# A change to a kernel

A Trainium2 kernel in raw Bass. Each change is traced through the code before it is run; then its result is given, and at the end why.

## The inputs

From the reference program:

~~~python
D_MODEL = 1024
BATCH = 1
SEQ = 512
DEPTH = 2
CHUNK = 64
LEFT_CHUNKS = 8
BAND_CHUNKS = LEFT_CHUNKS + 1
N_HEADS = 16
HEAD_DIM = D_MODEL // N_HEADS
REL_CLIP = 128
LRU_WIDTH = ((4 * D_MODEL // 3 + 127) // 128) * 128
N_LRU_BLOCKS = 16
LRU_BLOCK = LRU_WIDTH // N_LRU_BLOCKS
LRU_C = 8.0
CONV_WIDTH = 4
D_FF = 4 * D_MODEL
N_A_LAYERS = DEPTH // 2
N_B_LAYERS = DEPTH - N_A_LAYERS
EPS = 1e-6
PLE_DIM = 256
HEAD_DIM_2 = 64
DA_HEADS = 4
DA_V = 2 * HEAD_DIM_2
DA_QK = DA_HEADS * 2 * HEAD_DIM_2
DA_WIDTH = DA_HEADS * DA_V
MLA_HEADS = 8
MLA_NOPE = 64
MLA_ROPE = 32
MLA_V = 64
MLA_Q_RANK = 256
MLA_KV_RANK = 128
MLA_WIDTH = MLA_HEADS * MLA_V
SW_HEADS = 8
SW_KV_HEADS = 2
SW_GROUP = SW_HEADS // SW_KV_HEADS
SW_WINDOW = 128
SW_WIDTH = SW_HEADS * HEAD_DIM_2
N_BRANCHES = 3
REL_BUCKETS = 32
REL_MAX_DIST = 128
BIAS_HEADS = DA_HEADS + SW_HEADS
Q_BLOCK = 128
ROPE_THETA = 10000.0
NEG = -1e30
IN_TOTAL = sum(IN_SIZES)
_drawn_inputs = setup_inputs
def setup_inputs(seed=0):
    out = dict(first_inputs(seed))
    for name, value in second_inputs(seed + 1).items():
        if name != "x":
            out[name + "_2"] = value
    return out
def setup_inputs(seed=0):
    import zlib
    import numpy as np
    out = dict(_drawn_inputs(seed))
    spreads = {}
    factors = {'lru_gate_a_b': 8.0,
     'lru_gate_x_b': 8.0,
     'kv_norm_g': 5.972,
     'kv_ada_b': 7.373,
     'k_norm_g': 8.0,
     'q_norm_g': 8.0,
     'rel_bias': 3.472,
     'rel_bias_2': 2.78,
     'da_lambda_2': 4.979,
     'da_subln_2': 18.399,
     'mla_q_norm_2': 8.0,
     'mla_kv_norm_2': 3.44,
     'sw_sinks_2': 35.405,
     'norm_post_2': 3.658}
    for name, (base, spread) in spreads.items():
        noise = np.random.default_rng([zlib.crc32(name.encode()), seed]).standard_normal(out[name].shape)
        drawn = base * np.exp(spread * noise) if base else spread * noise
        out[name] = __import__('jax').numpy.asarray(drawn.astype(out[name].dtype))
    for name, factor in factors.items():
        out[name] = (out[name] * factor).astype(out[name].dtype)
    return out
~~~

## The kernel

This version passes the check below. Parts that the changes do not touch are left out, as marked.

~~~python
from contextlib import ExitStack, contextmanager
import math
import numpy as np
import concourse.bass as bass
from concourse import mybir
F32 = mybir.dt.float32
F32R = mybir.dt.float32r
I32 = mybir.dt.int32
ALU = mybir.AluOpType
ACT = mybir.ActivationFunctionType
AX = mybir.AxisListType.X
P = 128
T = 512
D = 1024
KD = D // P
NT = T // P
W = 1408
KW = W // P
# ... lines 19 to 27 left out
IN_OFF = dict(zip("aq ak av az bq bkv bkr bz cq ck cv cz g".split(),
# ... lines 29 to 68 left out
    def done(self, ins, ev):
        ins.then_inc(self.sem, 1)
        if self.in_loop is None:
            self.total += 1
        else:
            self.local += 1
        self.plan["events"][ev] = (self.name, self.total + self.local, self.in_loop)
def build(nc, io, plan, counted):
    ctx = ExitStack()
    with ctx:
# ... lines 79 to 84 left out
        bh, bl = sb("bh", [P, KW, T], F32R), sb("bl", [P, KW, T], F32R)
# ... lines 86 to 98 left out
        ps = [ctx.enter_context(nc.psum_tensor(f"ps{b}", [P, T], F32)) for b in range(8)]
# ... lines 100 to 132 left out
        def program(L):
# ... lines 134 to 140 left out
            def need(ev, it=None):
                who, value, in_loop = counted["events"].get(ev, ("dve", 1, None))
                if in_loop is not None:
                    value = value + (L.i if it is None else it) * counted["per_iteration"][in_loop]
                e.wait_ge(sems[who], value)
# ... lines 146 to 149 left out
            def split(u0, it, q):
                p, k = place(u0, it, q)
                if act:
                    e.wait_ge(s_raw[p], 16 * (k + 1))
                    e.wait_ge(s_unit, 2 * k + p - 1)
                    e.activation(wh[p][:], raw[p][:], ACT.Copy).then_inc(s_hi, 1)
                if dve:
                    e.wait_ge(s_hi, 2 * k + p + 1)
                    e.tensor_tensor(wl[p][:], raw[p][:], wh[p][:].bitcast(F32), ALU.subtract)\
                     .then_inc(s_lo, 1)
# ... lines 160 to 239 left out
            def put(s, k, src, hi, lo):
                if act:
# ... lines 242 to 244 left out
                    done(e.activation(hi, src, ACT.Copy), f"{s}hi{k}")
# ... lines 246 to 248 left out
            def put_all(s, n, make, src, shift, hi, lo):
                for k in range(n + 1):
# ... lines 251 to 256 left out
                    if act and k < n:
# ... lines 258 to 260 left out
                        else:
                            i = e.activation(hi[:, k, :], src(k), ACT.Copy)
# ... lines 263 to 302 left out
            def idle_passes(k, bank=5):
                def run():
                    if pe:
                        for _ in range(k):
                            e.matmul(ps[bank][:], bh[:, 0, 0:P], bh[:, 1, :], start=True, stop=True)
# ... lines 308 to 357 left out
            def normed_tile(s, k, src, gain, shift, hi, y):
                if dve:
                    done(e.scalar_tensor_tensor(y(k), src(k), gain(k), ps[7][:], ALU.mult, ALU.mult), f"{s}y{k}")
                if act:
# ... lines 362 to 364 left out
                    else:
                        i = e.activation(hi[:, k, :], y(k), ACT.Copy)
# ... lines 367 to 398 left out
            def split_first(u, s, q):
                p, k = place(u, 0, 0)
                if act:
                    e.wait_ge(s_raw[p], 16 * (k + 1))
                    need(f"{s}half{q}")
                    done(e.activation(wh[p][:, 0:4, :], raw[p][:, 0:4, :], ACT.Copy), f"{s}wh{q}")
# ... lines 405 to 407 left out
            def split_second(u):
                p, k = place(u, 0, 0)
                if act:
                    e.wait_ge(s_unit, u - 1)
                    e.activation(wh[p][:, 4:8, :], raw[p][:, 4:8, :], ACT.Copy).then_inc(s_hi, 1)
# ... lines 413 to 425 left out
            def ahead(s, m, gain, hi, lo):
                if act:
                    done(e.activation(hi[:, m, :], hk(m), ACT.Copy, scale=gain(m)), f"{s}ahi{m}")
# ... lines 429 to 484 left out
            if dve:
                done(e.memset(bh[:, 0:2, :].bitcast(F32), 0.0), "i_zero")
# ... lines 487 to 549 left out
            if act:
                for q in range(2):
                    e.wait_ge(s_raw[q], 16)
                    e.activation(wh[q][:], raw[q][:], ACT.Copy).then_inc(s_hi, 1)
# ... lines 554 to 561 left out
            for k in range(KD):
# ... lines 563 to 569 left out
                if act:
# ... lines 571 to 586 left out
                    done(e.activation(xh[:, k, :], bT[:, k, :], ACT.Copy), f"n0hi{k}")
# ... lines 588 to 610 left out
            def conv_of(j, n):
# ... lines 612 to 616 left out
                else:
                    split(n + 2, 0, 0)
                if act:
                    done(e.activation(bD[:, j, :], ps[bk][:], ACT.Identity, scale=v("conv_w", j + 3 * KW),
                                      bias=v("conv_b", j)), f"A{j}c0")
                if dve:
                    need(f"A{j}c0")
                    for k in range(1, 4):
                        i = e.scalar_tensor_tensor(bD[:, j, k:T], ps[bk][:, 0:T - k], v("conv_w", j + (3 - k) * KW),
                                                   bD[:, j, k:T], ALU.mult, ALU.add)
                        if k < 4 - 1:
                            done(i, f"A{j}c{k}")
                            need(f"A{j}c{k}")
                        else:
                            i.then_inc(s_bank[bk], 1)
            def gelu_of(j, n):
# ... lines 633 to 637 left out
                else:
                    split(n + 2, 0, 0)
                early_dots(j, 0)
                if act:
                    if j:
                        e.wait_ge(s_bank[3 - b0], BK[3 - b0] + 1)
                    done(e.activation(x2, ps[bk][:], ACT.Square, scale=math.sqrt(0.044715)), f"A{j}sq")
                    e.wait_ge(s_bank[b0], BK[b0] + 2)
                    done(e.activation(bh[:, j, :], bD[:, j, :], ACT.Copy), f"A{j}hi")
                if dve:
                    need(f"A{j}sq")
                    done(e.scalar_tensor_tensor(x2, x2, 1.0, ps[bk][:], ALU.add, ALU.mult), f"A{j}in")
                    need(f"A{j}hi")
                    done(e.tensor_tensor(bl[:, j, :], bD[:, j, :], bh[:, j, :].bitcast(F32), ALU.subtract), f"A{j}lo")
                if act:
                    need(f"A{j}in")
                    done(e.activation(x2, x2, ACT.Tanh, scale=math.sqrt(2 / math.pi)), f"A{j}th")
                if dve:
                    need(f"A{j}th")
                    e.scalar_tensor_tensor(bC[:, j, :], x2, 1.0, ps[bk][:], ALU.add, ALU.mult).then_inc(s_bank[bk], 1)
            def gates_in(m, n):
                ba, bx = 4 + m % 2, 6 + m % 2
                if pe:
                    need(f"A{min(m + 1, KW - 1)}lo")
                ks = lru_tiles(m)
                unit_pe(n, 0, 0, [(bk, BK[bk], [3 * g + k - m + 1 for k in ks], ks, (bh, bl))
# ... lines 664 to 666 left out
                split(n + 2, 0, 0)
# ... lines 668 to 702 left out
            def rounded(m):
                if act:
                    need(f"Y{m}y")
                    done(e.activation(bh[:, m, :], bC[:, m, :], ACT.Copy), f"Y{m}hi")
                if dve:
                    need(f"Y{m}hi")
                    done(e.tensor_tensor(bl[:, m, :], bC[:, m, :], bh[:, m, :].bitcast(F32), ALU.subtract), f"Y{m}lo")
# ... lines 710 to 779 left out
            for j in range(KW):
                if pe:
                    p, k = place(u0, 0, j)
                    e.wait_ge(s_lo, 2 * k + p + 1)
                    for blk in range(UB):
# ... lines 785 to 790 left out
                        mm = mm3(ps[bk][:], p, blk, bh[:, kt, :], bl[:, kt, :], kt == 0, kt == KW - 1)
# ... lines 792 to 808 left out
                if not (dve and j == KW - 1):
                    split(u0 + 2, 0, j)
# ... lines 811 to 841 left out
            def mlp(s, g2, ada0, nxt, between, early=None):
# ... lines 843 to 846 left out
                for c in range(N_FF):
                    for n in range(2 * KD):
# ... lines 849 to 857 left out
                        elif not up:
                            unit_pe(u0, 0, i, [(bk, used, *FULL, (bh, bl))], before=by_tile(ev) if n == KD else None)
# ... lines 860 to 878 left out
                        elif up:
                            split(u0 + 2, 0, i)
                        elif act and not end:
                            split(u0 + 2, 0, i)
                        if up:
                            if act:
# ... lines 885 to 890 left out
                                done(e.activation(bh[:, n, :], bS[:, 2 + q, :], ACT.Copy), f"{ev}hi{n}")
# ... lines 892 to 907 left out
                        if not up and ((dve and (early or i < 2 * KD * N_FF - 1)) or (act and end)):
                            split(u0 + 2, 0, i)
                        if not end:
                            dots()
                        if dve and up:
                            need(f"{ev}hi{n}")
                            done(e.tensor_tensor(bl[:, n, :], bS[:, 2 + q, :], bh[:, n, :].bitcast(F32), ALU.subtract), f"{ev}lo{n}")
# ... lines 915 to 919 left out
            def norm_mod(s, n, src_cols, gain, region, fresh=None):
                sh, sc = src_cols
                mod_gain(s, n, sc, gain)
                if fresh is None:
                    rstd_of(s, KD, D, bTk, (idle_passes(3), idle_passes(4)), lambda: split(U[0] + 1, 0, 0))
# ... lines 925 to 929 left out
            def copy_out(bank, used, dst):
                if act:
                    e.activation(dst, ps[bank][:], ACT.Copy).then_inc(s_bank[bank], 1)
# ... lines 933 to 944 left out
            def pair_steps(s, steps, sc, pt):
# ... lines 946 to 984 left out
                def turned(n, m):
                    if act:
                        if n >= 2:
                            need(f"{s}{n - 2}pv")
                        if whole(n):
                            if m:
                                need(f"{s}{n}t1")
                                done(e.activation(pt(n, 0)[:, 0:2 * steps[n]["nk"]], ps[4 + n % 2][:, 0:2 * steps[n]["nk"]], ACT.Copy), f"{s}{n}pt1")
                        else:
                            need(f"{s}{n}t{m}")
                            done(e.activation(pt(n, m)[:, 0:steps[n]["nk"]], ps[4 + m][:, 0:steps[n]["nk"]], ACT.Copy), f"{s}{n}pt{m}")
                def values(n):
                    st = steps[n]
                    if pe:
# ... lines 999 to 1007 left out
                        done(mm, f"{s}{n}pv")
                def inverses(t):
                    c = 8 * (t % 2)
                    if dve:
                        need(f"{s}{NT * t + NT - 1}ex1")
                        if t >= 2:
                            need(f"{s}{t - 2}spread")
                        done(e.reciprocal(crow[:, RI + c:RI + c + 8], crow[:, RS + c:RS + c + 8]), f"{s}{t}ri")
                return scores, maximum, exponential, turn, turned, values, inverses
            def spread(s, t, bank):
                need(f"{s}{t}ri")
                for i in range(NT):
                    for m in range(2):
                        c = RI + 8 * (t % 2) + 2 * i + m
                        mm = e.matmul(ps[bank][HD * m:HD * m + HD, P * i:P * i + P], crow[:, c:c + 1].to_broadcast([P, HD]), ident,
                                      start=True, stop=True)
                done(mm, f"{s}{t}spread")
# ... lines 1025 to 1041 left out
            def query_norm(k):
                if dve and k >= 3:
                    need(f"Qlo{k - 3}")
                normed_tile("Q", k, hk, q_gain, q_shift, bh, q_y)
                if k:
                    put_lo("Q", k - 1, q_y, q_shift, bh, bl)
# ... lines 1048 to 1052 left out
                    done(e.matmul(ps[4 + j % 2][:], ones64, squares(j), start=True, stop=True), f"K{j}sum")
                if act:
                    need(f"K{j}sum")
                    done(e.activation(roots(j), ps[4 + j % 2][:], ACT.Sqrt, scale=1.0 / HD, bias=v("eps")), f"K{j}root")
            def query_sums(j):
                r = crow[:, 512 + 8 * j:520 + 8 * j]
                if pe:
                    e.wait_ge(s_bank[j % 4], BK[j % 4] + 1)
                    need(f"QP{j - 2}root" if j > 1 else f"K{6 + j}root")
                    for t in range(NT):
                        mm = e.matmul(ps[4 + j % 2][:, 2 * t:2 * t + 2], squares(j)[:, P * t:P * t + P], cst[:, 2, 0:P:HD],
                                      start=True, stop=True)
                    done(mm, f"QP{j}sum")
                if act:
                    need(f"QP{j}sum")
                    done(e.activation(r, ps[4 + j % 2][:, 0:2 * NT], ACT.Sqrt, scale=1.0 / HD, bias=v("eps")), f"QP{j}root")
                if dve:
                    need(f"QP{j}root")
                    done(e.reciprocal(r, r), f"QP{j}r")
            for q in range(2):
                split_first(u0 + 2 + q, "KV", q)
            for j in range(KD):
                bk = j % 4
                if j == 0:
                    first_pair(u0, BK, "KV", xh, xl)
                elif j in (2, 3):
                    after_pair(u0 + j, bk, BK[bk], "KV", j % 2, xh, xl)
                elif j > 1:
                    unit_pe(u0, 0, j, [(bk, BK[bk], *FULL, (xh, xl))])
                if act:
                    unit_read(u0, 0, j)
                if j < 2:
                    split_second(u0 + 2 + j)
                else:
                    split(u0 + 2, 0, j)
                if act:
                    done(e.activation(bC[:, j, :], ps[bk][:], ACT.Copy), f"K{j}out")
                    if j > 1:
                        need(f"K{j - 2}sum")
                    e.activation(squares(j), ps[bk][:], ACT.Square).then_inc(s_bank[bk], 1)
                BK[bk] += 1
                if j > 1:
                    for m in (0, 1) if j == 2 else (j - 1,):
                        head_sums(m)
                if j % 2:
                    query_norm(j - 1)
                    query_norm(j)
                elif j:
                    key_scale(j // 2 - 1)
            put_lo("Q", KD - 1, q_y, q_shift, bh, bl)
            U[0] += KD
            u0 = U[0]
            for j in range(KD):
                bk = j % 4
                unit_pe(u0, 0, j, [(bk, BK[bk], *FULL, (bh, bl))], before=by_tile("Q") if j == 0 else None)
                if act:
                    unit_read(u0, 0, j)
                split(u0 + 2, 0, j)
                if act:
                    done(e.activation(bT[:, j, :], ps[bk][:], ACT.Copy, scale=sm[:, SG8:SG8 + 1]), f"QP{j}out")
                    need(f"QP{j - 2}sum" if j > 1 else f"K{6 + j}sum")
                    e.activation(squares(j), ps[bk][:], ACT.Square).then_inc(s_bank[bk], 1)
                if j == 0:
                    head_sums(KD - 1)
                BK[bk] += 1
                if j:
                    query_sums(j - 1)
                if j % 2 == 0 or j == KD - 1:
                    key_scale(min(3 + (j + 1) // 2, KD - 1))
            U[0] += KD
            u0 = U[0]
            raw_v, v_tok = bC[:, 8, :], lambda j: bC[:, 9 + j % 2, :].rearrange("p (i f) -> p i f", i=NT)
            o_all = lambda j: bT[:, 8 + j % 2, :]
            p_rows = [bD[:, 8, :], bD[:, 9, :], bD[:, 10, :], bT[:, 10, :]]
            N = KD * NT
            def bias_load(j):
                e.dma_start(bS[:, 2 * (j % 2):2 * (j % 2) + 2, :], io["attn_bias"][j]).then_inc(s_bias, 16)
            def value_out(j):
                if act:
                    unit_read(u0 + j, 0, 0)
# ... lines 1133 to 1139 stand in the diff
                if pe and j >= 2:
                    need(f"A{j - 2}y")
                turn_tile(f"V{j}", 1, BK[1], lambda i: raw_v[:, P * i:P * i + P], lambda: e.wait_ge(s_bank[0], BK[0] + 1))
                if dve:
                    need(f"V{j}tt")
                    e.tensor_copy(v_tok(j), by_block(ps[1][:])).then_inc(s_bank[1], 1)
                BK[1] += 1
            def out_spread(j, bank):
                if pe:
                    spread("A", j, bank)
                if dve:
                    need(f"A{4 * j + 3}pv")
                    need(f"A{j}spread")
# ... lines 1153 to 1158 stand in the diff
            def out_low(j):
                if dve:
                    need(f"Ohi{j}")
                    done(e.tensor_tensor(bl[:, j, :], o_all(j), bh[:, j, :].bitcast(F32), ALU.subtract), f"Olo{j}")
            def first_step(j):
                need(f"K{j}")
                need(f"QP{j}out")
            steps = []
            for n in range(N):
                j, i = n // NT, n % NT
                nk = P * (i + 1)
                steps.append(dict(
                    q=[bT[HD * m:HD * m + HD, j, P * i:P * i + P] for m in range(2)],
                    k=[bC[HD * m:HD * m + HD, j, 0:nk] for m in range(2)], nk=nk,
                    ready=(lambda j=j: first_step(j)) if i == 0 else (lambda: None),
                    scale=[r_q(j, i, m) for m in range(2)], bias=[bS[:, 2 * (j % 2) + m, T - nk:T] for m in range(2)],
                    v=[[v_tok(j)[:, b, HD * m:HD * m + HD] for b in range(i + 1)] for m in range(2)]))
            scores, maximum, exponential, turn, turned, values, inverses = pair_steps(
                "A", steps, lambda n, m: bA[:, 2 * (n % 2) + m, :], lambda n, m: p_rows[2 * (n % 2) + m])
            if act:
                need(f"M0{N_FF - 1}lo{KD - 1}")
                bias_load(0)
            blocks(u0, 0, xh, xl, range(KD))
            value_out(0)
            query_sums(KD - 1)
            if dve:
                for k in range(2):
                    e.wait_ge(s_ada[k], 16 * (AD[k] + ADA_MLP // 2 * N_FF + 1))
            def pair_tiles(q, tiles):
                if pe:
                    p, k = place(u0 + KD, 0, q)
                    if tiles[0] == 0:
                        e.wait_ge(s_lo, 2 * k + p + 1)
                        e.wait_ge(s_bank[q], BK[q] + 1)
                    for kt in tiles:
                        need(f"Ohi{kt}")
                        need(f"Olo{kt}")
                        mm = mm3(ps[q][:], p, kt, bh[:, kt, :], bl[:, kt, :], kt == 0, kt == KD - 1)
                        if kt == KD // 2 - 1:
                            done(mm, f"Ohalf{q}")
                    if tiles[-1] == KD - 1:
# ... lines 1200 to 1215 stand in the diff
                    if j:
                        need(f"A{n - 1}st1")
                    bias_load(j + 1)
# ... lines 1219 to 1224 stand in the diff
                if 0 <= n < N:
                    turn(n)
# ... lines 1227 to 1232 stand in the diff
                        value_turn(j)
                    if i == NT - 1 and j < KD - 1:
                        value_out(j + 1)
                if 0 <= n - 1 < N:
                    if pe and (n - 1) % NT == 0:
                        e.wait_ge(s_bank[1], BK[1] + 1)
# ... lines 1239 to 1248 stand in the diff
            NB[0] += KD
            u0, b = U[0], list(BK)
            for q in range(2):
                split_first(u0 + 2 + q, "O", q)
            for n in range(KD):
                bk, used, end = n % 4, b[n % 4] + n // 4, n >= KD - 2
                if n in (2, 3):
                    after_pair(u0 + n, bk, used, "O", n % 2, bh, bl)
                elif n > 1:
                    unit_pe(u0, 0, n, [(bk, used, *FULL, (bh, bl))])
                if act or dve:
                    unit_read(u0, 0, n)
                if n < 2:
                    split_second(u0 + 2 + n)
                elif act and not end:
                    split(u0 + 2, 0, n)
                if dve:
                    e.scalar_tensor_tensor(h[:, n, :], ps[bk][:], mod[:, 64 + n:65 + n], h[:, n, :],
                                           ALU.mult, ALU.add).then_inc(s_bank[bk], 1)
                square("M1n", n, hk(n), bTk(n), lambda: e.wait_ge(s_bank[bk], used + 2))
                squares_added("M1n", n, KD, bTk)
                if n >= 2:
                    if (dve and n < KD - 1) or (act and end):
                        split(u0 + 2, 0, n)
                if n == KD - 2:
                    root_table("M1n")
            U[0] += KD
            for q in range(4):
                BK[q] += KD // 4
            norm_mod("M1n", 4, (72, 80), v("norm2_g", 8, 8), bTk)
            R = slice(0, P)
            cos_t, sin_t, t0, t1 = bA[R, 0, :], bA[R, 1, :], bA[R, 2, :], bA[R, 3, :]
            def rotary_table(c, n):
                if act and (c, n) == (0, 8):
                    for k in range(2):
                        e.wait_ge(s_ada[k], 16 * (AD[k] + ADA_MLP // 2 * N_FF + 1))
                    e.dma_start(t0.bitcast(I32), io["pos"]).then_inc(s_aux, 16)
                    e.dma_start(crow[:, 0:512], io["da_l"]).then_inc(s_crow, 16)
                    e.dma_start(crow[:, 576:704], io["mask"]).then_inc(s_crow, 16)
                if dve and (c, n) == (1, 0):
                    e.wait_ge(s_crow, 48)
                    e.wait_ge(s_aux, 16)
                    done(e.tensor_copy(sin_t, t0.bitcast(I32)), "R0")
                    need("R0")
                    invf = vec[R, VEC["inv_freq"]:VEC["inv_freq"] + 1]
                    done(e.tensor_scalar(sin_t, sin_t, invf, None, ALU.mult), "R1")
                    need("R1")
                    done(e.tensor_scalar(t0.bitcast(I32), sin_t, 1 / (2 * math.pi), None, ALU.mult), "R2")
                    need("R2")
                    done(e.tensor_copy(t1, t0.bitcast(I32)), "R3")
                if dve and (c, n) == (1, 2):
                    prev = "R3"
                    for k, part in enumerate(TWO_PI):
                        need(prev)
                        done(e.scalar_tensor_tensor(sin_t, t1, -part, sin_t, ALU.mult, ALU.add), f"R4{k}")
                        prev = f"R4{k}"
                if dve and (c, n) == (1, 4):
                    need(f"R4{len(TWO_PI) - 1}")
                    done(e.tensor_scalar(cos_t, sin_t, math.pi / 2, None, ALU.add), "R5")
                    need("R5")
                    done(e.tensor_scalar(t0, cos_t, PI_IN, 2 * math.pi, ALU.is_gt, ALU.mult), "R6")
                    need("R6")
                    done(e.tensor_tensor(cos_t, cos_t, t0, ALU.subtract), "R7")
                    need("R7")
                    for k, t in enumerate((cos_t, sin_t)):
                        done(e.tensor_scalar(t, t, PI_IN, -PI_IN, ALU.min, ALU.max), f"R8{k}")
                if act and (c, n) == (1, 6):
                    need("R81")
                    for t in (cos_t, sin_t):
                        done(e.activation(t, t, ACT.Sin), "R9")
                if (dve or pe) and (c, n) == (1, 8):
                    need("R9")
            mlp("M1", 88, None, "L0n", rotary_table, (lambda k: v("pre_g", k), xh, xl))
            C_RQ, C_RK, C_SSQ, C_NEG, C_SUB, C_ES, C_CF, C_JUNK = 704, 708, 712, 728, 744, 746, 754, 756
            col = lambda c, n=1: crow[:, c:c + n]
            diagonal = crow[:, 576:704]
            NARROW, WIDE = [0, 1], [2, 3, 4, 5, 0, 1]
            ring, pool_of_banks = [0], [NARROW]
            def banks(which):
                ring[0], pool_of_banks[0] = 0, which
# ... lines 1329 to 1352 left out
            def unit_half(it, part):
# ... lines 1354 to 1359 left out
                if pe:
# ... lines 1361 to 1364 left out
                    if it.kind == "sum":
                        e.wait_ge(s_bank[bank], used + 1)
                        for kt in range(4):
# ... lines 1368 to 1371 left out
                            mm = mm3(ps[bank][:], p, 4 * part + kt, bh[:, o, :], bl[:, o, :], kt == 0, kt == 3)
# ... lines 1373 to 1404 left out
            def unit_out(it, sums_first=0, low_later=False):
# ... lines 1406 to 1413 left out
                if it.kind == "copy" and act:
                    e.activation(it.dst, src, ACT.Copy).then_inc(s_bank[bank], 1)
# ... lines 1416 to 1423 left out
                if it.kind == "low":
                    if act:
                        done(e.activation(bC[:, 7 + it.k, :], src, ACT.Square), it.name + "sq")
                        done(e.activation(bh[:, 8 + it.k, :], src, ACT.Copy, scale=it.dst), it.name + "hi")
                    if dve:
                        need(it.name + "hi")
                        e.scalar_tensor_tensor(bl[:, 8 + it.k, :], src, it.dst, bh[:, 8 + it.k, :].bitcast(F32),
                                               ALU.mult, ALU.subtract).then_inc(s_bank[bank], 1)
                if act or not low_later:
                    split(it.u + 2, 0, 0)
                for m in range(sums_first, 2) if it.kind == "sum" else ():
                    sum_out(it, m)
                for m in range(2) if it.last else ():
                    y, at = bT[:, it.k + m, :], Y_AT[it.k + m]
                    if act:
                        need(f"{it.name}y{m}")
                        done(e.activation(bh[:, at, :], y, ACT.Copy, scale=0.5), f"{it.last}hi{it.k + m}")
                    if dve:
                        need(f"{it.last}hi{it.k + m}")
                        done(e.scalar_tensor_tensor(bl[:, at, :], y, 0.5, bh[:, at, :].bitcast(F32), ALU.mult, ALU.subtract),
# ... lines 1444 to 1459 left out
            def da_pair(s, q, k, bias, v_rows, sc, pt, o_rows):
# ... lines 1461 to 1508 left out
                def turned(n):
                    if act:
                        need(f"{s}{n}t")
                        if n >= 2:
                            need(f"{s}{n - 2}pv")
                        done(e.activation(pt(n)[:, 0:nk(n)], ps[4 + n % 2][:, 0:nk(n)], ACT.Copy), f"{s}{n}pt")
                def values(n):
                    if pe:
# ... lines 1517 to 1522 left out
                        done(mm, f"{s}{n}pv")
                def results(n):
                    o = o_rows(n // NT)[:, n % NT, :]
                    if dve:
                        need(f"{s}{n}pv")
# ... lines 1528 to 1534 left out
            def low_pair(s, steps, sc, pt):
# ... lines 1536 to 1612 left out
                def turned(n):
                    if act:
                        nk = steps[n]["nk"]
                        if n >= 2:
                            need(f"{s}{n - 2}pv")
                        if whole(n):
                            need(f"{s}{n}t1")
                            done(e.activation(pt(n, 0)[:, 0:2 * nk], ps[4 + n % 2][:, 0:2 * nk], ACT.Copy), f"{s}{n}pt1")
                        else:
                            for m in range(2):
                                need(f"{s}{n}t{m}")
                                done(e.activation(pt(n, m)[:, 0:nk], ps[4 + m][:, 0:nk], ACT.Copy), f"{s}{n}pt{m}")
                def values(n):
                    st = steps[n]
                    if pe:
# ... lines 1628 to 1637 left out
                        done(mm, f"{s}{n}pv")
                def inverses(t):
                    c = 8 * (t % 2)
                    if dve:
                        need(f"{s}{NT * t + NT - 1}ex1")
                        if steps[NT * t]["sink"]:
                            need(f"{s}{NT * t + NT - 1}es")
                            done(e.tensor_tensor(col(RS + c, 8), col(RS + c, 8), col(ES + c, 8), ALU.add), f"{s}{t}sk")
                            need(f"{s}{t}sk")
                        if t >= 2:
                            need(f"{s}{t - 2}spread")
                        done(e.reciprocal(col(RI + c, 8), col(RS + c, 8)), f"{s}{t}ri")
                return scores, maximum, exponentials, turn, turned, values, inverses
            def gated_turn(s, t, rows_, ready, z, at, scale):
# ... lines 1652 to 1661 left out
                if act:
                    e.wait_ge(s_bank[bank], used + 2)
                    done(e.activation(bh[:, at, :], z, ACT.Copy), f"{s}hi{t}")
            def gated_spread(s, t, p, z):
                bank, used = grab()
                if pe:
                    e.wait_ge(s_bank[bank], used + 1)
                    spread(p, t, bank)
                if dve:
                    need(f"{p}{NT * t + NT - 1}pv")
                    done(e.scalar_tensor_tensor(z, ps[6 + t % 2][:], 0.5, z, ALU.mult, ALU.mult), f"{p}{t}y")
                    need(f"{p}{t}y")
                    need(f"{p}{t}spread")
                    e.tensor_tensor(z, z, ps[bank][:], ALU.mult).then_inc(s_bank[bank], 1)
                if act:
                    e.wait_ge(s_bank[bank], used + 2)
                    done(e.activation(bh[:, Z_AT[t], :], z, ACT.Copy), f"{s}hi{t % 4}")
                gated_low(s, t % 4, z, Z_AT[t])
            Z_AT = [4, 5, 6, 7, 0, 1, 2, 3]
            def gated_low(s, t, z, at):
                if dve:
                    need(f"{s}hi{t}")
                    done(e.tensor_tensor(bl[:, at, :], z, bh[:, at, :].bitcast(F32), ALU.subtract), f"{s}lo{t}")
# ... lines 1685 to 1698 left out
            for l in range(2):
# ... lines 1700 to 1702 left out
                ah, al = (bh, bl) if l else (xh, xl)
# ... lines 1704 to 1723 left out
                def value_split(a):
                    if act:
                        unit_read(U[0], 0, a)
                    split(U[0] + 2, 0, a)
# ... lines 1728 to 1772 left out
                for t in range(NT):
                    if act:
                        done(e.activation(bT[:, t, :], ps[2 + t][:], ACT.Copy, scale=sm[:, t:t + 1]), f"{n}v{t}")
# ... lines 1776 to 1781 left out
                N = 4 * NT
# ... lines 1783 to 1820 left out
                for k in range(-1, N + 2):
                    if 0 <= k - 2 < N:
                        results(k - 2)
                    if 0 <= k < N:
                        combine(k)
                    if dve and k == N - 1:
                        split(rope_key.u + 2, 0, 0)
                    if k + 1 < N:
# ... lines 1829 to 1834 left out
                    if k + 1 < N:
                        exponentials(k + 1)
                    if k == N - 1:
                        low_sums(n + "B")
                    if 0 <= k < N:
# ... lines 1840 to 1842 left out
                    if 0 <= k < N:
                        turned(k)
                    if 0 <= k - 1 < N:
# ... lines 1846 to 1848 left out
                    if k == N - 1:
# ... lines 1850 to 1852 left out
                if act:
                    need(n + f"D{N - 1}ssq")
# ... lines 1855 to 1867 left out
                def low_rank(blks, name, bank, used):
# ... lines 1869 to 1871 left out
                    for c, (blk, src) in enumerate(blks):
                        mm = mm3(ps[bank][:], p, blk, bh[:, src, :], bl[:, src, :], c == 0, c == len(blks) - 1)
# ... lines 1874 to 1880 left out
                for t in range(4):
# ... lines 1882 to 1884 left out
                    if act:
# ... lines 1886 to 1889 left out
                        e.activation(qn(t), ps[bank][:], ACT.Copy).then_inc(s_bank[bank], 1)
                split(U[0] + 2, 0, 0)
                U[0] += 1
                bank, used = grab()
                if pe:
# ... lines 1895 to 1898 left out
                    done(mm, s + "spread")
                if act:
                    need(s + "spread")
                    e.activation(bA[:, 2, :], ps[bank][:], ACT.Copy).then_inc(s_bank[bank], 1)
                if dve:
                    e.wait_ge(s_bank[bank], used + 2)
                for r in range(2):
# ... lines 1906 to 1908 left out
                    if act:
                        need(f"{s}qr{r}")
                        e.activation(raw_rope(r), ps[bank][:], ACT.Copy).then_inc(s_bank[bank], 1)
# ... lines 1912 to 1922 left out
                split(U[0] + 2, 0, 0)
                U[0] += 1
                for t in range(4):
                    gated_turn(n + "A", t, da_rows(t), lambda: need(f"{n}An{t}"), bS[:, t, :], t, col(C_SUB))
# ... lines 1927 to 1932 left out
                for t in range(NT):
                    bank, used = grab()
                    if pe:
# ... lines 1936 to 1941 left out
                        e.matmul(ps[bank][:], bh[:, 10, r], wlk, start=True, stop=False)
                        e.matmul(ps[bank][:], bl[:, 10, r], whk, start=False, stop=False)
                        mm = e.matmul(ps[bank][:], bh[:, 10, r], whk, start=False, stop=True)
# ... lines 1945 to 1948 left out
                    if act:
# ... lines 1950 to 1955 left out
                        e.activation(vt(t), ps[bank][:], ACT.Copy, scale=col(C_RK + t)).then_inc(s_bank[bank], 1)
                split(U[0] + 2, 0, 0)
                U[0] += 1
                for t in range(4):
                    gated_low(n + "A", t, bS[:, t, :], t)
                low_used = list(BK)
                banks(NARROW)
                gA, sA = gates_and_sums(n + "E", 0, [bT[:, 8, :], bT[:, 9, :]] * 4, n + "A", first=True)
# ... lines 1964 to 1971 left out
                NM = 4 * NT
                N = 2 * NM
# ... lines 1974 to 1981 left out
                for k in range(N):
# ... lines 1983 to 2006 left out
                scores, maximum, exponentials, turn, turned, values, inverses = low_pair(
# ... lines 2008 to 2024 left out
                assert len(items) == N + 2
                def bias_load(t):
                    e.dma_start(sw_bias(t), io["sw_bias"][t]).then_inc(s_bias, 16)
                for k in range(-1, N + 2):
                    if 0 <= k - 2 < N and (k - 2) % NT == NT - 1:
                        inverses((k - 2) // NT)
                    if k + 1 < N:
# ... lines 2032 to 2040 left out
                    if k + 1 < N:
                        exponentials(k + 1)
                    if 0 <= k < N:
# ... lines 2044 to 2057 left out
                    if 0 <= k < N:
                        turned(k)
                    if 0 <= k - 1 < N:
                        values(k - 1)
                    if k % NT == 1 and 5 <= k < N:
# ... lines 2063 to 2075 left out
                for m in range(KD):
                    bk, used, end = m % 4, b[m % 4] + m // 4, m >= KD - 2
                    for part, x in ((0, 0), (0, 1), (1, 0), (1, 1)) if pe and m == 0 else ((0, bk), (1, bk)) if pe and m > 1 else ():
# ... lines 2079 to 2082 left out
                        for kt in range(4 * part, 4 * part + 4):
# ... lines 2084 to 2087 left out
                            mm = mm3(ps[x][:], p, kt, bh[:, at, :], bl[:, at, :], kt == 0, kt == KD - 1)
# ... lines 2089 to 2092 left out
                    if not end:
                        split(u0 + 2, 0, m)
                    if act:
                        e.activation(bC[:, m, :], ps[bk][:], ACT.Copy).then_inc(s_bank[bk], 1)
                    square(s + "z", m, bC[:, m, :], zsq(m), lambda: e.wait_ge(s_bank[bk], used + 2))
                    squares_added(s + "z", m, KD, zsq)
                    if end:
                        split(u0 + 2, 0, m)
                    if m == 1:
                        if dve:
                            e.wait_ge(s_aux, 32 + 16 * l)
                        for k in range(2):
                            if act:
                                e.wait_ge(s_aux, 32 + 16 * l)
                                done(e.activation(bh[:, 1 + k, :], bD[:, k, :], ACT.Copy), f"{n}phi{k}")
                            if dve:
                                need(f"{n}phi{k}")
                                done(e.tensor_tensor(bl[:, 1 + k, :], bD[:, k, :], bh[:, 1 + k, :].bitcast(F32), ALU.subtract),
# ... lines 2111 to 2116 left out
                def side(i):
# ... lines 2118 to 2124 left out
                    for kt in range(2):
                        mm = mm3(ps[m][:], p, 2 * m + kt, bh[:, 1 + kt, :], bl[:, 1 + kt, :], kt == 0, kt == 1)
# ... lines 2127 to 2133 left out
                def side_out(i):
                    q, m = i // 4, i % 4
                    if act:
# ... lines 2137 to 2140 left out
                        e.activation(bT[:, i, :], ps[m][:], ACT.Copy).then_inc(s_bank[m], 1)
                for i in range(2):
                    side_out(i)
                for i in range(KD):
# ... lines 2145 to 2148 left out
                    if act and i in (2, 4):
                        split(u0 + 2, 0, i // 2 - 1)
# ... lines 2151 to 2155 left out
                    if act:
                        need(f"{n}xy{i}")
                        done(e.activation(xh[:, i, :], h[:, i, :], ACT.Copy), f"{n}xhi{i}")
# ... lines 2159 to 2161 left out
                    if dve and i in (3, 4):
                        split(u0 + 2, 0, i - 3)
# ... lines 2164 to 2174 left out
                for m in range(KD):
# ... lines 2176 to 2201 left out
                    elif m > 1 and not end:
                        split(u0 + 2, 0, m)
# ... lines 2204 to 2207 left out
                    if m == 0:
                        split(u0 + 2, 0, 1)
# ... lines 2210 to 2214 left out
                    if l == 0:
                        early = (lambda k: v("pre_g", 8 + k), bh, bl)
# ... lines 2217 to 2223 left out
                        if end:
                            split(u0 + 2, 0, m)
# ... lines 2226 to 2451 left out
~~~

## The check

Each version is built for the chip and then run in the instruction-level simulator with its race detector on. The run must end, and the outputs must be finite and agree with the reference within bounds. A version can fail by a data race, a semaphore race, a deadlock, NaN or inf, wrong values, a read of memory that it has not written, or a refusal by the build. The simulator fills memory that was never written with NaN and refuses most reads of bytes that still belong to an earlier tile.

## Change 1, to the kernel above

~~~diff
--- before.py
+++ after.py
@@ -1133,7 +1133,7 @@
                     if j:
                         need(f"V{j - 1}tt")
                 copy_out(0, BK[0], raw_v)
-                if act:
+                if act and j:
                     split(u0 + j + 2, 0, 0)
                 BK[0] += 1
             def value_turn(j):
@@ -1153,6 +1153,23 @@
                     done(e.tensor_copy(o_all(j), ps[6 + j % 2][:]), f"A{j}o")
                     need(f"A{j}o")
                     done(e.tensor_tensor(o_all(j), o_all(j), ps[bank][:], ALU.mult), f"A{j}y")
+                if act:
+                    need(f"A{j}y")
+                    done(e.activation(bh[:, j, :], o_all(j), ACT.Copy), f"Ohi{j}")
+            def last_spread():
+                j = KD - 1
+                if pe:
+                    need(f"A{N - 1}st0")
+                    spread("A", j, 2)
+                if dve:
+                    need(f"A{j}spread")
+                    done(e.tensor_copy(o_all(j), ps[2][:]), f"A{j}o")
+            def last_out():
+                j = KD - 1
+                if dve:
+                    need(f"A{N - 1}pv")
+                    need(f"A{j}o")
+                    done(e.tensor_tensor(o_all(j), o_all(j), ps[6 + j % 2][:], ALU.mult), f"A{j}y")
                 if act:
                     need(f"A{j}y")
                     done(e.activation(bh[:, j, :], o_all(j), ACT.Copy), f"Ohi{j}")
@@ -1200,16 +1217,19 @@
                         mm.then_inc(s_unit, 1)
             for n in range(-1, N + 2):
                 j, i = n // NT, n % NT
-                if 0 <= n - 2 < N and (n - 2) % NT == NT - 1:
+                if 0 <= n - 2 < N - 1 and (n - 2) % NT == NT - 1:
                     inverses((n - 2) // NT)
+                if n == N:
+                    inverses(KD - 1)
+                    last_spread()
                 if n + 1 < N:
                     scores(n + 1)
                     if dve and i == NT - 1:
                         need(f"QP{j + 1}r")
                         e.wait_ge(s_bias, 16 * (j + 2))
                     maximum(n + 1)
-                if dve and (n < 0 or 0 < n < N and i == 0):
-                    split(u0 + max(j, 0) + 2, 0, 0)
+                if dve and 0 <= n < N and i == 0:
+                    split(u0 + j + 2, 0, 0)
                 if i == 2 and 6 <= n < N:
                     out_low((n - 6) // NT)
                 if act and i == 0 and 0 <= j < KD - 1:
@@ -1219,6 +1239,10 @@
                 if 0 <= n < N and j < KD - 1:
                     blocks(u0 + j + 1, 0, xh, xl, range(2 * i, 2 * i + 2))
                 if 0 <= n < N and j == KD - 1:
+                    if i == NT - 1:
+                        if pe:
+                            need(f"A{KD - 2}y")
+                        pair_tiles(1, range(0, 2))
                     pair_tiles(0, range(2 * i, min(2 * i + 2, KD - 1)))
                 if n + 1 < N:
                     exponential(n + 1, 0)
@@ -1227,6 +1251,8 @@
                     turned(n, 0)
                 if n + 1 < N:
                     exponential(n + 1, 1)
+                if act and n < 0:
+                    split(u0 + 2, 0, 0)
                 if 0 <= n < N:
                     turned(n, 1)
                     if i == 0:
@@ -1239,10 +1265,9 @@
                     values(n - 1)
                 if i == 1 and 5 <= n < N:
                     out_spread((n - 5) // NT, 1)
-            pair_tiles(1, range(0, KD // 2))
-            out_spread(KD - 1, 4)
+            last_out()
             out_low(KD - 1)
-            pair_tiles(1, range(KD // 2, KD - 1))
+            pair_tiles(1, range(2, KD - 1))
             for q in range(2):
                 pair_tiles(q, range(KD - 1, KD))
             U[0] += KD
~~~

### Trace

**Step 1. Hunks in order.**
- a. `value_out`: ACT's `split` is skipped for j = 0 (touches `wh`, `s_hi`).
- b. `last_spread` and `last_out` are added: PSUM banks 2 and 7, `o_all(7)` = `bT[:, 9, :]`, `bh[:, 7, :]`, events `A7spread`, `A7o`, `A7y`, `Ohi7`.
- c. The in-loop `inverses` no longer runs for n-2 = 31. It runs at n = N = 32, followed by `last_spread`.
- d. DVE's split of unit u0+2 moves from n = -1 to n = 0.
- e. At n = 31, `pair_tiles(1, range(0, 2))` is added, behind `need(A6y)` on PE (bank 1).
- f. ACT's split of u0+2 goes to n = -1, after `exponential(0, 1)`.
- g. The tail: `out_spread(KD - 1, 4)` is replaced by `last_out()`, and bank 1's tiles are cut into 0-1, 2-6 and 7.

**Step 2. Are the splits still one per unit, in order?** Here N = 32 and NT = 4. ACT: u0+2 at n = -1 (the only n < 0), then `value_out(j + 1)` at n = 3, 7, ..., 27 splits u0+3 to u0+9. DVE: n = 0 gives j = 0, u0+2; n = 4 gives u0+3; n = 28 gives u0+9. Before the change DVE took u0+2 at n = -1 and skipped n = 0. Both lists have the same eight units in rising order, so the `s_hi` and `s_lo` counts are unchanged.

**Step 3. Can the later split of u0+2 hang?** ACT waits `s_unit` at 2k+p-1, which means unit u0 is finished; PE issues `blocks(u0, 0, xh, xl, range(KD))` before the loop. ACT first runs `exponential(0, ...)`, which depends on DVE's `maximum(0)` and PE's `scores(0)`, both at n = -1 and neither behind this split. DVE at n = 0 runs `maximum(1)`, fed by PE's `scores(1)`, then waits `s_hi`, which ACT raises at the end of its n = -1. PE first uses u0+2 in `blocks(u0 + 2, ...)` at n = 4. PE's n = 0 uses u0+1, split in the preceding projection loop at j = 7. ACT's next `unit_read` is in `value_out(1)` at n = 3. Its body is left out, but DVE's split of u0+2 is already queued at n = 0 and depends on nothing ACT does from there on. No cycle shows.

**Step 4. Inverses at n = 32.** The new bound admits n-2 = 3, 7, ..., 27, so t = 0 to 6, and t = 7 comes once at n = 32. It needs `A31ex1`, which ACT makes in n = 30. It also needs `A5spread`, which PE makes at n = 25. The reciprocal slot is c = 8, last held by t = 5, so that wait protects it. t = 6 is in slot c = 0, read by `out_spread(6, 1)` at n = 29; there is no overlap.

**Step 5. Is bank 2 free when `last_spread` writes it?** PE does `need(A31st0)` and then, inside `spread`, `need(A7ri)`. The lines that create `st0` are left out, so does the order rest on that name? If the event were missing, `need` would fall back to ("dve", 1), which holds nothing. However, `A7ri` is a DVE completion queued after `maximum(31)` (n = 30), and it follows `A31ex1` on ACT. The Trainium skill's PSUM page states that the ScalarE and VectorE queues are strict FIFO, so DVE reads for the step-31 scores, and the ACT exponentials, lie before it. PE's own score matmuls are older in its order, and MATMULs complete in program order. The bank is free even without relying on the name.

**Step 6. Readers and the next writer of bank 2.** DVE copies `ps[2][:]` after `need(A7spread)`, the event on the last of eight matmuls that cover both 64-partition halves and all four 128-column blocks. Each has `start=True` and none accumulates, so the whole bank is defined. The next write of bank 2 is n = 2 of the following loop. Could it overrun the copy, since the copy raises no `s_bank[2]`? PE must first pass `need(Olo7)` in `pair_tiles(q, range(7, 8))`. `Olo7` follows `Ohi7`, which follows `A7y`, which waits `A7o`. The copy has finished by then.

**Step 7. `o_all(7)` reuses the row of `o_all(5)`.** Old readers: ACT for `Ohi5`, DVE in `out_low(5)` at n = 26 ((26-6)//4 = 5), which itself waits `Ohi5`. PE waits `Olo5` in `pair_tiles(0, range(4, 6))` at n = 30, before `A7spread`; DVE's copy waits that. Both old reads are ordered before the new write. The queries occupy `bT` rows 0-7 and `p_rows` uses row 10, so row 9 is clear of both.

**Step 8. `last_out`.** DVE waits `A31pv` and `A7o`, then multiplies SBUF `o_all(7)` by `ps[7]` (6 + 7 % 2). One PSUM input is legal, and the read-after-write on DVE has its semaphore wait, as the skill's VectorE page demands. `values(31)` on PE runs at n = 32, after `last_spread`. Can PE stall there for DVE while DVE stalls for PE? DVE's n = 32 waits are only `A31ex1`, `A5spread` and `A7spread`. PE's `A7ri` wait comes from DVE before its spread wait. ACT's `turned(31, ...)` needs PE's `turn(31)` from n = 31, already issued. So PE passes the spread, then `values(31)`, then DVE passes `A31pv`. The product is spread times pv, the same two factors as before in the other order.

**Step 9. Bank 1 at n = 31.** Previous users: `value_turn(7)` at n = 28, whose reader raises `s_bank[1]`, and `out_spread(6, 1)` at n = 29, read for `A6y`. PE waits `A{KD - 2}y` = `A6y`, and inside `pair_tiles`, `tiles[0] == 0` waits `s_bank[1]` at BK[1]+1 and `s_lo` for unit u0+9. DVE makes that low part at n = 28 from ACT's split at n = 27, which needs unit u0+7, run in n = 24 to 27. `Ohi0`, `Olo0`, `Ohi1`, `Olo1` date from n = 10 at the latest. No wait points forward.

**Step 10. Does anything disturb bank 1's open group?** kt = 0 starts at n = 31; kt = 1 follows. Until tiles 2-6, PE issues tile 6 into bank 0, values 30 and 31 into the values banks (6 and 7 by the reads), and the spread into bank 2. `out_spread` at i == 1 needs n < 32, so n = 33 is out, and no `value_turn` follows n = 28. No second `start` strikes bank 1. The tiles are 0-1, 2-6, 7: each once, with stop at kt = 7.

**Step 11. Events moved with it.** `Ohalf1` is raised at kt = 3, now within `range(2, 7)`. `split_first` waits it before overwriting weight tiles 0-3, all read by then. `s_unit` is still raised by tile 7, q = 0 before q = 1. Tile 6 needs `Olo6` (DVE, n = 30). The dropped bank-4 spread takes no wait that another line needs: bank 4's turned data now simply goes unused afterwards by this section.

**Step 12. Weighing.** No fault was met. The riskiest new access is PE's spread into bank 2; `need(A7ri)` closes it on entry, and `need(Olo7)` through `A7o` closes it on exit. Second is bank 1's early group, closed by `need(f"A{KD - 2}y")`. What remains uncertain is the left-out bodies of `pair_steps` and `unit_read`. The forecast is that the version passes.

Verdict before the run: it passes the check (chance of passing: 91 in 100).

### Result

The version passed the check.

## Why change 1 passed

A near version failed with a data race:

~~~text
PsumBankConflict: PSUM bank conflict (core 0): PE WRITE(ps1) and the earlier DVE READ(ps1) both use PSUM bank 1, partitions 0-31, and nothing orders them: the earlier instruction is DVE instruction #745 and engine PE is only synchronized with DVE instructions through #743.
Prior Instruction I-19529 : DVE TensorTensor wait:S[lane_dve]>=540 out=[dt.float32@bT_set+4096:[[5632, 128], [1, 512]]] in=[dt.float32@bT_set+4096:[[5632, 128], [1, 512]], dt.float32@ps1_set:[[512, 128], [1, 512]]] op=AluOpType.mult  update:S[lane_dve]++1
[cut]
~~~

From that version to this one:

~~~diff
--- before.py
+++ after.py
@@ -1241,4 +1241,6 @@
                 if 0 <= n < N and j == KD - 1:
                     if i == NT - 1:
+                        if pe:
+                            need(f"A{KD - 2}y")
                         pair_tiles(1, range(0, 2))
                     pair_tiles(0, range(2 * i, min(2 * i + 2, KD - 1)))
~~~

The place most likely to break is bank 1 at n = 31. The added `pair_tiles(1, range(0, 2))` starts writing `ps[1]` soon after `out_spread(6, 1)` of n = 29 has used it. DVE reads that spread in the product ending in `f"A{j}y"`. This read raises no `s_bank[1]`, so the wait `e.wait_ge(s_bank[q], BK[q] + 1)` in `pair_tiles` is already met by the copy in `value_turn(7)`. Only `need(f"A{KD - 2}y")` on PE, that is `A6y`, orders the read before the write.

The near version lacks exactly those two lines. Its message names a PE write of `ps1` against DVE's earlier multiply reading `ps1`, with PE synchronized only through #743 while the reader is #745. The multiply's output starts at `bT_set+4096`; counted in elements, that is row 8 of 512 columns, so `o_all(6)`, the `A6y` product.

The deciding rule comes from the message and from the PSUM page of the Trainium skill: two engines on one bank and quadrant must be ordered. Before the change, bank 1's tiles ran after the loop and began at `range(0, KD // 2)`; the near version's fault comes from moving tiles 0 and 1 into n = 31.

On a chip. No chip run of this version is shown, and a pass in the simulator leaves that open.

The trace in hindsight. Step 9 decided it: it named `out_spread(6, 1)` as the bank's last user and `A6y` as PE's wait, which the near run confirms. Step 12 ranked bank 2 riskiest and bank 1 second; the near run shows bank 1 exposed, and no run removes bank 2's waits.

Step 10 is false by omission: "PE issues tile 6 into bank 0, values 30 and 31 into the values banks ... and the spread into bank 2". `turn(31)` is also issued after `pair_tiles` at n = 31, into bank 4 or 5 by ACT's reads, so its conclusion stands.

Steps 3, 5 and 8 rested partly on left-out bodies. The pass settles these doubts for the simulator, including that no deadlock arises from the moved splits.

To carry over. When accumulation into a PSUM bank is moved earlier, list the bank's last readers and check whether each raises the semaphore the new write waits on; a reader that raises only its own event needs a wait on that event or on one that follows it, as `Olo7` follows `A7o`.
